# A change to a kernel

A Trainium2 kernel in raw Bass. Each change is traced through the code before it is run; then its result is given, and at the end why.

## The inputs

From the reference program:

~~~python
D_MODEL = 1024
BATCH = 1
SEQ = 512
DEPTH = 2
CHUNK = 64
N_META = 16
PAD_FRONT = 128 - N_META
Q_BLOCK = 128
NORM_EPS = 1e-6
NEG_INF = -1e30
A_HEADS = 8
A_DIM = 64
IDX_HEADS = 8
IDX_DIM = 64
IDX_SCALE = (IDX_DIM ** -0.5) * (IDX_HEADS ** -0.5)
TOPK_MAX = 256
B_HEADS = 4
B_DK = 64
B_DV = 128
GLA_GATE_RANK = 16
GLA_TAU = 16.0
C_HEADS = 4
C_DK = 64
C_DV = 128
ROPE_BASE = 10000.0
D_HEADS = 8
D_DIM = 64
REL_BUCKETS = 32
REL_MAX_DIST = 128
SPLIT_AB = (A_HEADS * A_DIM, A_HEADS * A_DIM, A_HEADS * A_DIM, A_HEADS * A_DIM,
            IDX_HEADS * IDX_DIM, IDX_DIM, IDX_HEADS,
            B_HEADS * B_DK, B_HEADS * B_DK, B_HEADS * B_DV, B_HEADS * B_DV, GLA_GATE_RANK)
SPLIT_CD = (C_HEADS * C_DK, C_HEADS * C_DK, C_HEADS * C_DV, C_HEADS * C_DV,
            D_HEADS * D_DIM, D_HEADS * D_DIM, D_HEADS * D_DIM, D_HEADS * D_DIM)
W_AB = sum(SPLIT_AB)
W_CD = sum(SPLIT_CD)
MIX_AB = A_HEADS * A_DIM + B_HEADS * B_DV
N_EVEN = (DEPTH + 1) // 2
def setup_inputs(seed=0):
    out = dict(first_inputs(seed))
    for name, value in second_inputs(seed + 1).items():
        if name != "x":
            out[name + "_2"] = value
    return out
def setup_inputs(seed=0):
    import zlib
    import numpy as np
    out = dict(_drawn_inputs(seed))
    spreads = {}
    factors = {'rel_bias': 6.849,
     'a_q_a_norm_2': 8.0,
     'a_kv_a_norm_2': 6.006,
     'a_q_head_norm_2': 8.0,
     'a_k_head_norm_2': 8.0,
     'ffn2_norm_2': 8.0,
     'a_pool_scale_2': 7.666}
    for name, (base, spread) in spreads.items():
        noise = np.random.default_rng([zlib.crc32(name.encode()), seed]).standard_normal(out[name].shape)
        drawn = base * np.exp(spread * noise) if base else spread * noise
        out[name] = __import__('jax').numpy.asarray(drawn.astype(out[name].dtype))
    for name, factor in factors.items():
        out[name] = (out[name] * factor).astype(out[name].dtype)
    return out
~~~

## The kernel

This version passes the check below. Parts that the changes do not touch are left out, as marked.

~~~python
import numpy as np
import concourse.bass as bass
from concourse import mybir
from contextlib import ExitStack
F32 = mybir.dt.float32
F32R = mybir.dt.float32r
BF16 = mybir.dt.bfloat16
ALU = mybir.AluOpType
ACT = mybir.ActivationFunctionType
AX = mybir.AxisListType
P = 128
D = 1024
KT = D // P
SEQ = 512
META = 16
T = SEQ + META
# ... lines 17 to 30 left out
LH = 4
# ... lines 32 to 45 left out
def shape_constants():
# ... lines 47 to 63 left out
    lg = np.log(1.0 - 2.0 ** (-5.0 - np.arange(LH)))
    out["decay"] = np.concatenate([np.where(same, np.exp(lg[h] * np.maximum(c - s, 0)), 0.0) for h in range(LH)], 1)
    out["chunk_tri"] = np.concatenate([same * 1.0] * 2, 1)
    i = np.arange(CH)
    out["xi"] = np.concatenate([np.exp(lg[2 * q + p // HD][:, None] * (i + 1)[None, :]) for q in range(2)], 1)
    out["zeta"] = np.stack([np.exp(lg[h] * (CH - 1 - p % CH)) for h in range(LH)], 1)
    out["zeta_meta"] = np.stack([np.exp(lg[h] * (META - 1 - np.minimum(p, META - 1))) for h in range(LH)], 1)
    out["chunk_decay"] = np.stack([np.exp(lg[2 * q + p // HD] * CH) for q in range(2)], 1)
    out["suffix"] = -1.0 * (s >= c)
    out["minus_one"] = -np.ones((P, P))
# ... lines 74 to 82 left out
    cd = ("decay", "xi", "zeta", "zeta_meta", "chunk_decay", "suffix", "not_before")
# ... lines 84 to 86 left out
    for n, a in out.items():
        i = 1 if n in cd else 2 if n in mla else 3 if n in turn else 0
# ... lines 89 to 116 left out
def weight_plan():
# ... lines 118 to 176 left out
    for q in range(D // BC):
        for part, ev in ((1, "DD"), (2, "DD"), (0, "DD")):
            blocks.append(Block(("c_w_in_2", 0), (0, D), [(part * D + q * BC, BC, 0)], ev))
# ... lines 180 to 213 left out
def program(nc, inp, const_in, buckets_in, out, bias_line):
    ctx = ExitStack()
    sems = {}
    def S(name):
        if name not in sems:
            sems[name] = ctx.enter_context(nc.semaphore(name))
        return sems[name]
    ps = ctx.enter_context(nc.psum_tensor("ps", [P, 8, 512], F32))
# ... lines 222 to 228 left out
    XA, XB = 16512, 20736
    K = [at("K0", 24960, [P, CONST_DATA[0].shape[1]]), None, None, None]
    gain = at("gain", 25600, [P, NROWS + 8])
    rstd = at("rstd", 25720, [P, T])
    tmp = at("tmp", 26248, [P, 2, T])
    rtok = at("rtok", 27304, [P, NT + 1])
    minus_r0 = at("minus_r0", 25472, [P, P], F32R)
    sum_high, sum_low = at("sum_high", 26248, [P, T], F32R), at("sum_low", 26776, [P, T], F32R)
    both_high, both_low = at("both_high", 28016, [P, SEQ], F32R), at("both_low", 28528, [P, SEQ], F32R)
    S0, GA, GB = 27312, 44760, 48984
    def const(name, c0=0, n=None, rows=P):
        pack, at_, width = CONST[name]
        return K[pack][0:rows, at_ + c0:at_ + (width if n is None else c0 + n)]
    ident = const("ident")
# ... lines 243 to 251 left out
    agT = at("agT", 34096, [P, 4, T])
# ... lines 253 to 282 left out
    weighed = at("weighed", XA, [P, 512])
    factors = at("factors", XA + 512, [P, 512])
    bm = at("bm", 17536, [P, 2, T])
    mx = at("mx", 37552, [P, 2 + 2 * HEADS, 1])
    lg = at("lg", 41840, [P, 2, T])
    pt_first = at("pt_first", 42896, [P, 2, 5 * P])
    pt = at("pt", XB, [P, 4, 5 * P])
# ... lines 290 to 372 left out
    xcols = slice(META, T)
    order = ["ab", "cd", "ffn0", "mla", "qlat", "kvlat", "ffn1", "ffn2", "conv", "ffn3"]
    LATE = ["ab", "cd", "ffn0", "mla", "ffn1", "ffn2", "conv", "ffn3"]
    LATE_GAIN = {"ab": ROW_AT["norm_g"], "cd": ROW_AT["norm_g"] + 8, "ffn0": NROWS, "mla": ROW_AT["mix_norm_2"], "ffn1": ROW_AT["ffn2_norm_2"],
# ... lines 377 to 382 left out
    tiles_before, roots_before = {}, {}
    tiles = roots = 0
    for i_, name in enumerate(order):
        tiles_before[name], roots_before[name] = (i_, tiles), roots
        tiles += {"qlat": 3, "kvlat": 2}.get(name, KT)
        roots += 2 if name == "ffn0" else 1
# ... lines 389 to 404 left out
        for c0, n, to in blk.cols:
# ... lines 406 to 409 left out
        c0, n, to = blk.cols[-1]
# ... lines 411 to 421 left out
    def seven_both(name, k):
# ... lines 423 to 426 left out
        return tparts[T_ORDER.index(name)][:, k, :, :].rearrange("p a c -> p (a c)")
    def seven_high_part(name, k):
        return seven_both(name, k)[:, 0, :] if name[0] == "B" else tparts[T_ORDER.index(name)][:, k, 0, :]
# ... lines 430 to 433 left out
    def seven_sums_dve(dve, b):
        n = SEVENS.index(b)
# ... lines 436 to 439 left out
    def seven_high(act, b):
        n = SEVENS.index(b)
# ... lines 442 to 456 left out
    def seven_pe(pe, b, f, first):
        u, n = BLOCKS[b].unit0, SEVENS.index(b)
        for j, (left, right) in enumerate(zip(LEFT, RIGHT)):
# ... lines 460 to 462 left out
            elif left in ("S2", "S4", "S3"):
                pe.wait_ge(S("gate_copy"), 3 * n + ("S2", "S4", "S3").index(left) + 1)
            elif left == "A22":
                pe.wait_ge(S("gate_mid"), n + 1)
            if first and right[0] == "T":
                pe.wait_ge(S("formed_low"), 4 * f + T_ORDER.index(right) + 1)
# ... lines 469 to 478 left out
    def seven_copy(act, b):
        n = SEVENS.index(b)
# ... lines 481 to 483 left out
    def seven_dve(dve, b, r):
        n, u = SEVENS.index(b), BLOCKS[b].unit0
        a, z = slice(0, QN), slice(QN, SEQ)
# ... lines 487 to 512 left out
    def formed_sums_dve(dve, f, names):
        b = lambda row, col: bf[:, QT * row - QT:QT * row, QN * col - QN:QN * col]
        t = lambda name: tsum[T_ORDER.index(name)][:, :, :]
        sums = {"T1": (b(1, 2), b(1, 1), 1), "T3": (b(2, 2), b(1, 2), 1), "T2": (b(2, 2), t("T1"), 1), "T4": (b(2, 1), t("T2"), 3)}
        for name in names:
            p0, p1, after = sums[name]
# ... lines 519 to 543 left out
    def split_first_high(act, h):
        ks = slice(4 * h, 4 * h + 4)
        act.wait_ge(S("raw_ready_0" if h else "raw_first"), 16)
        nc.scalar.activation(wh[:, 0, ks, :], raw[:, 0, ks, :], ACT.Copy).then_inc(S("weights_high" if h else "first_high"), 1)
    def split_low(pool, b):
# ... lines 549 to 555 left out
        for k0 in range(0, k, 2):
            if b == 0 and k0 % 4 == 0:
                pool.wait_ge(S("weights_high" if k0 else "first_high"), 1)
            ks = slice(k0, min(k, k0 + 2))
# ... lines 560 to 602 left out
                if h:
                    last.then_inc(S("unit_done"), 1)
    def unit_steps(pe, units, hi, lo):
        for b, i in units:
            wait_slot(pe, BLOCKS[b].unit0 + i)
            for k in range(BLOCKS[b].kts):
                if i == 0 and k % 2 == 0:
# ... lines 610 to 616 stand in the diff
            wait_slot(pe, blk.unit0 + i)
            for k in range(blk.kts):
                if i == 0 and k % 2 == 0:
                    pe.wait_ge(S("weights_low"), low_count(b, k))
# ... lines 621 to 627 stand in the diff
               "ffn2": evacs_before(FIRST["ffn2"], "D") - KT, "conv": evacs_before(FIRST["conv_in"], "D") - KT,
               "ffn3": evacs_before(FIRST["conv_out"], "D")}
    def late_src(name, m):
        return H[:, m, :] if name in ("ab", "cd") else H[:, m, META:T]
    def late_pair(name, m):
        return (NH1[:, m, :], NL1[:, m, :]) if name in ("ab", "cd") else (NH2[:, m, :], NL2[:, m, :])
    def late_square_at(name, m):
        return tmp[:, m % 2, 0:T] if name in ("ab", "cd") else ps[:, 6 + m % 2, :]
    def late_high(act, name, m):
        g = gain[:, LATE_GAIN[name] + m:LATE_GAIN[name] + m + 1]
        if name == "ab":
# ... lines 639 to 644 left out
    def late_square(act, name, m):
        if m >= 2:
            act.wait_ge(S("square_added"), tiles_before[name][1] + m - 1)
        if name == "ffn0":
# ... lines 649 to 651 left out
    def late_pair_act(act, name, q, b):
        late_high(act, name, 2 * q)
        if q:
            late_square(act, name, 2 * q - 1)
        if q < KT // 2 - 1:
            split_high(act, b)
            late_high(act, name, 2 * q + 1)
            late_square(act, name, 2 * q)
        else:
            late_high(act, name, KT - 1)
# ... lines 662 to 668 stand in the diff
        dve.wait_ge(S("norm_high"), tiles_before[name][1] + m + 1)
        nc.vector.scalar_tensor_tensor(out=lo, in0=late_src(name, m), scalar=g, in1=hi.bitcast(F32), op0=ALU.mult,
                                       op1=ALU.subtract).then_inc(S("norm_low"), 1)
    def late_add(dve, name, m):
        w = T if name in ("ab", "cd") else SEQ
        n = tiles_before[name][1] + m
        dve.wait_ge(S("square"), n + 1)
        if m:
            dve.wait_ge(S("square_added"), n)
            if name == "ffn0":
                nc.vector.tensor_tensor(both[:, :], ps[:, 4 + m % 2, :], both[:, :], ALU.add)
            ins = nc.vector.tensor_tensor(rstd[:, 0:w], late_square_at(name, m), rstd[:, 0:w], ALU.add)
            if name == "ffn0" and m == KT - 1:
                step(dve, ins)
                ins = nc.vector.scalar_tensor_tensor(out=both[:, :], in0=rstd[:, 0:SEQ], scalar=EPS, in1=both[:, :], op0=ALU.mult, op1=ALU.add)
            ins.then_inc(S("square_added"), 1)
        else:
            if name == "ffn0":
                nc.vector.tensor_copy(both[:, :], ps[:, 4, :])
            nc.vector.tensor_copy(rstd[:, 0:w], late_square_at(name, 0)).then_inc(S("square_added"), 1)
    def late_parts_act(act, name):
        w = T if name in ("ab", "cd") else SEQ
        act.wait_ge(S("square_added"), tiles_before[name][1] + KT)
        nc.scalar.activation(sum_high[:, 0:w], rstd[:, 0:w], ACT.Copy).then_inc(S("sum_high"), 1)
        if name == "ffn0":
            nc.scalar.activation(both_high[:, :], both[:, :], ACT.Copy).then_inc(S("sum_high"), 1)
# ... lines 695 to 718 stand in the diff
                    nc.tensor.matmul(ps[:, 5, :], minus_r0[:, :], part[:, :], start=x == 0, stop=x == 1)
            for x, part in enumerate((sum_high, sum_low)):
                last = nc.tensor.matmul(ps[:, 4, :], minus_r0[:, :], part[:, 0:SEQ], start=x == 0, stop=x == 1)
        last.then_inc(S("norm_summed"), 1)
    def late_root_act(act, name):
        i = tiles_before[name][0]
        act.wait_ge(S("norm_summed"), i + 1)
        if name in ("ab", "cd"):
            nc.scalar.activation(rtok[0:META, 0:1], ps[0:META, 4, 300:301], ACT.Sqrt, scale=-1.0 / D, bias=EPS)
            nc.scalar.activation(rtok[:, 1:NT + 1], ps[:, 4, 301:301 + NT], ACT.Sqrt, scale=-1.0 / D, bias=EPS)
            ins = nc.scalar.activation(halves(rstd[:, :], T), banks(4, T), ACT.Sqrt, scale=-1.0 / D, bias=EPS)
        else:
            if name == "ffn0":
                nc.scalar.activation(both[:, :], ps[:, 5, :], ACT.Sqrt, scale=-1.0 / D, bias=EPS * EPS).then_inc(S("norm_root"), 1)
            ins = nc.scalar.activation(rstd[:, 0:SEQ], ps[:, 4, :], ACT.Sqrt, scale=-1.0 / D, bias=EPS)
        ins.then_inc(S("norm_root"), 1)
    def late_scale_dve(dve, name):
        i = tiles_before[name][0]
        dve.wait_ge(S("norm_root"), roots_before[name] + 1)
        if name in ("ab", "cd"):
            nc.vector.reciprocal(rtok[0:META, 0:1], rtok[0:META, 0:1])
            nc.vector.reciprocal(rtok[:, 1:NT + 1], rtok[:, 1:NT + 1]).then_inc(S("parts_ready"), 1)
        w = T if name in ("ab", "cd") else SEQ
        if name == "ffn0":
            step(dve, nc.vector.reciprocal(both[:, :], both[:, :]))
            return
        step(dve, nc.vector.reciprocal(rstd[:, 0:w], rstd[:, 0:w]))
    def final_gain_dve(dve, m):
        step(dve, nc.vector.scalar_tensor_tensor(out=H[:, m, META:T], in0=H[:, m, META:T], scalar=gain[:, ROW_AT["final_g"] + m:ROW_AT["final_g"] + m + 1],
                                                 in1=rstd[:, 0:SEQ], op0=ALU.mult, op1=ALU.mult))
    def late_ready(pe, name):
        n = tiles_before[name][1]
# ... lines 751 to 757 left out
    def lat_act(act, m):
        n = tiles_before["qlat"][1] + m
        act.wait_ge(S("evac_dve"), UNITS[BLOCKS[FIRST["mla_in"]].unit0 + LAT_UNIT[m]][1])
        nc.scalar.activation(lath[:, m, :], lat_src(m), ACT.Copy, scale=lat_gain(m)).then_inc(S("norm_high"), 1)
        if m >= 2:
            act.wait_ge(S("square_added"), n - 1)
        nc.scalar.activation(tmp[:, m % 2, 0:SEQ], lat_src(m), ACT.Square).then_inc(S("square"), 1)
    def lat_dve(dve, m):
        n = tiles_before["qlat"][1] + m
# ... lines 767 to 771 left out
        if m in (0, 3):
            nc.vector.tensor_copy(acc, tmp[:, m % 2, 0:SEQ]).then_inc(S("square_added"), 1)
        else:
            dve.wait_ge(S("square_added"), n)
            nc.vector.tensor_tensor(acc, acc, tmp[:, m % 2, 0:SEQ], ALU.add).then_inc(S("square_added"), 1)
    def lat_sum_pe(pe):
        pe.wait_ge(S("square_added"), tiles_before["kvlat"][1] + 2)
        for which in range(2):
            for t in range(NT):
                last = nc.tensor.matmul(ps[:, 4, which * NT + t:which * NT + t + 1], lat_squares[:, which, t * P:(t + 1) * P], const("minus_one", 0, 1),
                                        start=True, stop=True)
            last.then_inc(S("norm_summed"), 1)
    def lat_root_act(act):
        act.wait_ge(S("norm_summed"), tiles_before["kvlat"][0] + 1)
# ... lines 786 to 791 left out
    def lat_ready(pe, m0):
        n = tiles_before["qlat"][1] + m0
# ... lines 794 to 798 left out
    def step(eng, ins):
        key = "dve_step" if eng is dve_e[0] else "act_step" if eng is act_e[0] else "pool_step"
        chain[key] = chain.get(key, 0) + 1
# ... lines 802 to 804 left out
    def tri_const(kind):
        return (lambda p_: const("chunk_tri")) if kind == "gla" else (lambda p_: const("decay", 256 * p_, 256))
# ... lines 807 to 809 left out
    def gate_mul(dve, tag, i, src, gate, tile, off=0):
# ... lines 811 to 821 left out
        ins.then_inc(S(tag + "_gated"), 1)
# ... lines 823 to 829 left out
    def gate_act(act, tag, i, tile0, tile, off=0):
        c0, n = token_tile(tile)
        c0 -= off
        act.wait_ge(S(tag + "_gated"), i + 1)
        t4 = tmp[:, i % 2, 0:4 * n].rearrange("p (q c) -> p q c", q=4)
        nc.scalar.activation(mixparts[tag](tile0)[0][:, :, c0:c0 + n], t4, ACT.Copy).then_inc(S(tag + "_mix_high"), 1)
    class Soft:
        def __init__(self, tag, tiles, q, k, v, width, scale, bias, off, lg, pt, weighed, factors, mx, gate, tile0, meta, banks, fill=None, between=None,
                     gate_ready=None, spare=None, one_bank=False, negated=False, pairs=False):
            self.tag, self.tiles, self.q, self.k, self.v = tag, tiles, q, k, v
            self.width, self.scale, self.bias, self.off, self.lg, self.pt = width, scale, bias, off, lg, pt
            self.weighed, self.factors, self.mx, self.gate, self.tile0, self.meta = weighed, factors, mx, gate, tile0, meta
# ... lines 842 to 847 stand in the diff
        def probs(self, i):
            return pt_first[:, i % 2, :] if i < self.skip else self.pt[:, i % 4, :]
        def probs_free(self, i):
            return i - 1 if i < self.skip else i - 3
        def sums(self, ti):
            return 2 + HEADS * (ti % 2)
        def tail_slots(self, ti):
# ... lines 855 to 871 left out
    def soft_pe(pe, A, ready):
        tg = A.tag
# ... lines 874 to 891 left out
        def turn(i):
# ... lines 893 to 901 left out
            if A.meta:
                last = nc.tensor.transpose(ps[0:META, A.meta_at, 0:n], A.lg[0:n, i % 2, 0:META], ident[0:n, 0:n])
            k0 = META if A.meta else 0
            for j in range(t):
                last = nc.tensor.transpose(ps[:, A.turn_at[i % len(A.turn_at)], j * P:j * P + n], A.lg[0:n, i % 2, k0 + j * P:k0 + (j + 1) * P], ident[0:n, 0:n])
            last.then_inc(S(tg + "_probs_turned"), 1)
        def values(i):
            t, h = A.steps[i]
            c0, n = token_tile(t)
            ti, p_ = i // HEADS, h // 2
            if i + 1 >= A.skip:
# ... lines 913 to 920 stand in the diff
                for y in range(2):
                    last = nc.tensor.matmul(ps[y * HD:(y + 1) * HD, A.out_at[ti % 2], p_ * P:p_ * P + n], A.v(kt, h + y), A.probs(i + y)[:, a0:a0 + n],
                                            start=(x == 0), stop=(x == len(kts) - 1))
                    if x == len(kts) - 1:
                        last.then_inc(S(tg + "_values"), 1)
        def spread(ti):
            c0, n = A.tail_slots(ti)
# ... lines 928 to 933 left out
            for p_ in range(4):
                last = nc.tensor.transpose(ps[:, A.spread_at, p_ * P:p_ * P + n], A.factors[0:n, p_ * P:(p_ + 1) * P], ident[0:n, 0:n])
# ... lines 936 to 952 left out
    def soft_dve(dve, A, ready):
        tg = A.tag
        ready(dve)
        N = len(A.steps)
        def logits(i):
# ... lines 958 to 965 left out
            if A.negated:
                nc.vector.tensor_tensor_reduce(out=A.lg[0:n, i % 2, 0:w], in0=A.flat(i)[0:n, 0:w], in1=b, scale=A.scale(t, n, h), scalar=BIG,
                                               op0=ALU.add, op1=ALU.min, accum_out=A.mx[0:n, i % 2, :]).then_inc(S(tg + "_logits"), 1)
                return
            if A.parts(i) == 1:
                o, z = A.lg[0:n, i % 2, 0:w], ps[0:n, s0, 0:w]
            else:
                o, z, b = halves(A.lg[0:n, i % 2, 0:w], w), ps[0:n, s0:s0 + 2, 0:w // 2], halves(b, w)
            nc.vector.scalar_tensor_tensor(out=o, in0=z, scalar=A.scale(t, n, h), in1=b, op0=ALU.mult, op1=ALU.add).then_inc(S(tg + "_logits"), 1)
            dve.wait_ge(S(tg + "_logits"), i + 1)
            nc.vector.tensor_reduce(A.mx[0:n, i % 2, :], A.lg[0:n, i % 2, 0:w], AX.X, ALU.max, negate=True).then_inc(S(tg + "_max"), 1)
# ... lines 977 to 983 left out
        def invert(ti):
            c0, n = A.tail_slots(ti)
            dve.wait_ge(S(tg + "_exp"), HEADS * ti + HEADS)
            r = A.mx[0:n, A.sums(ti):A.sums(ti) + HEADS, :]
            step(dve, nc.vector.reciprocal(r, r))
            nc.vector.tensor_copy(A.factors[0:n, :].rearrange("p (h e) -> p h e", h=HEADS), r.broadcast_to([n, HEADS, HD])).then_inc(S(tg + "_recip"), 1)
        def weigh(ti):
            c0, n = A.tail_slots(ti)
            dve.wait_ge(S(tg + "_spread"), ti + 1)
            w4 = A.weighed[:, 0:4 * n].rearrange("p (q c) -> p q c", q=4)
# ... lines 994 to 1000 left out
        def gated(ti):
# ... lines 1002 to 1006 left out
            w4 = A.weighed[:, 0:4 * n].rearrange("p (q c) -> p q c", q=4)
            s4 = ps[:, A.out_at[ti % 2], :].rearrange("p (q c) -> p q c", q=4)[:, :, 0:n]
            t4 = tmp[:, ti % 2, 0:4 * n].rearrange("p (q c) -> p q c", q=4)
            nc.vector.tensor_tensor(t4, s4, w4, ALU.mult).then_inc(S(tg + "_gated"), 1)
# ... lines 1011 to 1027 left out
        ti = len(A.tiles) - 1
# ... lines 1029 to 1032 left out
    def soft_act(act, A, ready):
        tg = A.tag
        ready(act)
        N = len(A.steps)
        def exps(i):
# ... lines 1038 to 1044 left out
            x = A.sums(ti) + h
            nc.scalar.activation(A.lg[0:n, i % 2, 0:w], A.lg[0:n, i % 2, 0:w], ACT.Exp, bias=A.mx[0:n, i % 2, :], scale=-1.0 if A.negated else 1.0,
                                 accum_out=A.mx[0:n, x, :]).then_inc(S(tg + "_exp"), 1)
# ... lines 1048 to 1099 left out
    def ffn_dve(dve, f):
        formed_sums_dve(dve, f, ("T1", "T3"))
        late_scale_dve(dve, f"ffn{f}")
        r = both[:, :] if f == 0 else rstd[:, 0:SEQ]
        for b0, t0, pairs in ffn_blocks(f):
# ... lines 1105 to 1132 left out
            for m in range(KT):
                if f == 0 and t0 == 0:
                    if m == 0:
                        dve.wait_ge(S("norm_root"), roots_before["ffn0"] + 2)
                        step(dve, nc.vector.reciprocal(rstd[:, 0:SEQ], rstd[:, 0:SEQ]))
# ... lines 1138 to 1148 left out
            if t0 == GROUPS[-1][0] and AFTER[f]:
                late_add(dve, AFTER[f], KT - 1)
                late_parts_dve(dve, AFTER[f])
    def ffn_pe(pe, f):
        n2, l2, g2, gl2 = (lambda m: NH2[:, m, :]), (lambda m: NL2[:, m, :]), (lambda m: GH[:, m, :]), (lambda m: GL[:, m, :])
        for b0, t0, pairs in ffn_blocks(f):
            first = t0 == 0
            for j in range(2 * pairs):
                if BLOCKS[b0 + j].form == "S":
                    seven_pe(pe, b0 + j, f, first and t0 + j == SEVEN_FROM)
                    continue
# ... lines 1160 to 1177 left out
    def mla_between(eng, i):
        if eng is act_e[0] and i == 2:
            split_high(eng, P_OUT + 3)
        if i - 1 in MLA_ENDS:
            u = 4 + MLA_ENDS.index(i - 1)
# ... lines 1183 to 1186 left out
    mla = Soft("mla", [1, 2, 3, 4], lambda h, c0, n: qtT[0:MQK, h, c0:c0 + n], lambda h, c0, n: ktT[0:MQK, h, c0:c0 + n],
               lambda kt, h: kvtok[:, kt - 1, h * P + HD:(h + 1) * P], lambda t: P * t, lambda t, n, h: qroot[0:n, t - 1, h:h + 1],
               lambda dve, i, t, h, n, w: const("causal", SEQ - P * t, w), META, mlg, mpt, mweighed, mfactors, mmx, None, 4, False, ((0, 1), (4, 6), None, (5, 7)),
# ... lines 1190 to 1293 left out
    def rope_tables_dve(dve):
# ... lines 1295 to 1299 left out
        for which, tab in ((0, qtab), (1, ktab)):
            for x, (name, g0) in enumerate((("mcos", HD), ("msin", HD + half), ("mcos", HD + half), ("msin", HD))):
                ins = nc.vector.tensor_tensor(tab[:, x, :, :], const(name).rearrange("p (t e) -> p t e", t=NT),
# ... lines 1303 to 1343 left out
    def pool_dve(dve, g):
# ... lines 1345 to 1352 left out
        step(dve, nc.vector.tensor_tensor(src[:, 0:16], src[:, 0:16], const("pool_head", 16 * g, 16), ALU.mult))
# ... lines 1354 to 1365 left out
    def second_dve(dve):
# ... lines 1367 to 1369 left out
        def in_evict(x):
            u = BLOCKS[M_IN].unit0 + x
            n = ROPE if x == 3 else P
            dst = kr[:, :] if x == 3 else ut[:, x - 6, :] if x >= 6 else lat_src(LAT_UNIT.index(x))
            dve.wait_ge(S("unit_done"), u + 1)
            nc.vector.tensor_tensor(dst, ps[0:n, bank_of(u), :], rstd[0:n, 0:SEQ], ALU.mult).then_inc(S("evac_dve"), 1)
        for x in range(6):
            in_evict(x)
            if x in LAT_UNIT:
                lat_dve(dve, LAT_UNIT.index(x))
# ... lines 1380 to 1407 left out
        nc.vector.tensor_tensor(rsq[:, :], rstd[:, 0:SEQ], rstd[:, 0:SEQ], ALU.mult)
        step(dve, nc.vector.memset(cu[:, :, 0:2], 0.0))
        for q in range(4):
# ... lines 1411 to 1416 left out
            for i in range(2):
# ... lines 1418 to 1429 left out
                step(dve, nc.vector.tensor_tensor(cy[:, i, :], cy[:, i, :], rstd[:, 0:SEQ], ALU.mult))
# ... lines 1431 to 1445 left out
    def second_pe(pe):
# ... lines 1447 to 1458 left out
        pe.wait_ge(S("norm_low"), tiles_before["kvlat"][1] + 2)
# ... lines 1460 to 1560 left out
    def dsa_between(eng, i):
# ... lines 1562 to 1567 left out
                if end == i - 2 and dsa_units[n] == (OG - 1, 1):
                    split_high(eng, OG + 1)
            elif end == i - 1:
                dsa_evict_dve(eng, n)
        if eng is dve_e[0] and i == 7:
            eng.wait_ge(S("unit_done"), BLOCKS[ag[-1][0]].unit0 + ag[-1][1] + 1)
            step(eng, nc.vector.memset(pt[:, :, 4 * P:5 * P], 0.0))
    dsa = Soft("dsa", [0, 1, 2, 3, 4],
# ... lines 1576 to 1582 stand in the diff
            pe_e[0].wait_ge(S("evac_dve"), evacs_before(FIRST["out_dsa"], "D"))
    def units_of(name):
        b = FIRST[name]
        n = {"aq": 2, "ak": 2, "av": 2, "ag": 2, "bv": 2, "bg": 2, "iq": 2}.get(name, 1)
        return [(b + q, i) for q in range(n) for i in range(len(BLOCKS[b].evac))]
    PAIRS = HEADS // 2
    def strip_of(h, at_, n, w):
        a = strip[0:n, h, T - 1 - at_:T - at_]
# ... lines 1591 to 1605 left out
    def index_pe(pe, steps):
        pe.wait_ge(S("evac_act"), evacs_before(FIRST["bv"], "A"))
        pe.wait_ge(S("evac_dve"), 1)
        for n in range(NT * PAIRS):
# ... lines 1610 to 1613 left out
            for x in range(2):
                for h in range(2):
                    r = slice(h * HD, h * HD + HD)
# ... lines 1617 to 1725 left out
    def ab_act(act, b, i):
# ... lines 1727 to 1740 left out
        elif name in ("ag", "bg"):
            g = {"ag": agT, "bg": bgT}[name][:, m, :]
# ... lines 1743 to 1746 left out
    def ab_dve(dve, b, i):
# ... lines 1748 to 1753 left out
        if name == "aq":
            c = slice(m % 2 * halfT, (m % 2 + 1) * halfT)
            nc.vector.scalar_tensor_tensor(out=aqT[:, m // 2, c], in0=ps[:, bank_of(u), 0:halfT], scalar=HD ** -0.5, in1=rstd[:, c],
                                           op0=ALU.mult, op1=ALU.mult).then_inc(S("evac_dve"), 1)
            return
        if name == "ak":
            c = slice(m % 2 * halfT, (m % 2 + 1) * halfT)
            nc.vector.tensor_tensor(akT[:, m // 2, c], ps[:, bank_of(u), 0:halfT], rstd[:, c], ALU.mult).then_inc(S("evac_dve"), 1)
            return
        n = 40 if name == "narrow" and i else P
        dst = (baw[:, :] if i else ikT[:, :]) if name == "narrow" else {"bq": bqT, "bk": bkT, "bg": bgT, "ag": agT}[name][:, m, :]
        nc.vector.scalar_tensor_tensor(out=halves(dst, T), in0=banks(bank_of(u), T, n), scalar=HD ** -0.5 if name == "bq" else 1.0,
                                       in1=halves(rstd[0:n, :], T), op0=ALU.mult, op1=ALU.mult).then_inc(S("evac_dve"), 1)
    def cd_name(b):
        return [n for n in ("cq", "ck", "cv", "cg", "dk", "dq0", "dv0", "dg0", "dq1", "dv1", "dg1", "out_ret") if FIRST[n] <= b][-1]
    def cd_act(act, b, i):
        name = cd_name(b)
        u = BLOCKS[b].unit0 + i
        if name in ("cv", "dv0", "dv1"):
            n = token_tile(i)[1]
            act.wait_ge(S("unit_done"), u + 1)
            act.wait_ge(S("parts_ready"), 2 if name[0] in "cd" else 1)
# ... lines 1776 to 1783 left out
    def cd_dve(dve, b, i):
# ... lines 1785 to 1792 left out
        elif name in ("ck", "dk"):
            dst = {"ck": ckT, "dk": dkT}[name][:, 2 * (b - FIRST[name]) + i, :]
            nc.vector.scalar_tensor_tensor(out=halves(dst, T), in0=banks(bank_of(u), T), scalar=HD ** -0.5 if name == "ck" else 1.0,
                                           in1=halves(rstd[:, :], T), op0=ALU.mult, op1=ALU.mult).then_inc(S("evac_dve"), 1)
        else:
            dst, m = {"cq": (cqT, 0), "cg": (cgT, 2 * (b - FIRST["cg"])), "dq0": (dqT, 0), "dq1": (dqT, 2), "dg0": (dgT, 0), "dg1": (dgT, 2)}[name]
            nc.vector.scalar_tensor_tensor(out=dst[:, m + i, :], in0=ps[:, bank_of(u), :], scalar=HD ** -0.5 if name in ("dq0", "dq1") else 1.0,
                                           in1=rstd[:, META:T], op0=ALU.mult, op1=ALU.mult).then_inc(S("evac_dve"), 1)
# ... lines 1801 to 1809 left out
    def rotate_pe(pe):
        pe.wait_ge(S("evac_dve"), evacs_before(FIRST["cv"], "D"))
        for i in range(4):
            if i == 3:
                pe.wait_ge(S("rotated_read"), 2)
            if i < 2:
                last = nc.tensor.matmul(ps[:, 4 + i, :], const("rot"), cqT[:, i, :], start=True, stop=True)
            else:
                for h in range(2):
                    last = nc.tensor.matmul(ps[:, 6 - 2 * (i % 2) + h, 0:halfT], const("rot"), ckT[:, i - 2, h * halfT:(h + 1) * halfT], start=True, stop=True)
            last.then_inc(S("rotated"), 1)
    def rotate_dve(dve, i):
# ... lines 1822 to 1827 left out
        if i < 2:
            ins = nc.vector.tensor_tensor(t0, ps[:, 4 + i, :], const("sin")[:, META:T], ALU.mult)
        else:
            ins = nc.vector.tensor_tensor(halves(t0, T), banks(6 - 2 * (i % 2), T), halves(const("sin"), T), ALU.mult)
        ins.then_inc(S("rotated_read"), 1)
        dve.wait_ge(S("rotated_read"), i + 1)
        step(dve, nc.vector.tensor_tensor(tmp[:, 1, 0:w], x[:, p_, :], const("cos")[:, T - w:T], ALU.mult))
        nc.vector.tensor_tensor(x[:, p_, :], t0, tmp[:, 1, 0:w], ALU.add).then_inc(S("rotary_done"), 1)
    def decayed_dve(dve):
        dve.wait_ge(S("rotary_done"), 4)
        for p_ in range(2):
            xi = const("xi", p_ * CH, CH).rearrange("p (a i) -> p a i", a=1).broadcast_to([P, 8, CH])
# ... lines 1840 to 1859 left out
    ret = Linear("ret", cqx, cqT, ckT, ckT, kh1, cv, tri_const("ret"), lambda p_, c: const("chunk_decay", p_, 1), state1, att1, ob1, stat1, cgT,
# ... lines 1861 to 1873 left out
    def keys_act(act, L):
        for t in range(NT + 1):
            n = token_tile(t)[1]
            act.wait_ge(S(L.tag + "_keys_turned"), t + 1)
            if L.zeta:
                for h in range(LH):
                    z = const("zeta" if t else "zeta_meta", h, 1, n)
# ... lines 1881 to 1884 left out
    def lin_turn(pe, L, t):
# ... lines 1886 to 1888 left out
        if k:
            pe.wait_ge(S(L.tag + "_gated"), k)
# ... lines 1891 to 1893 left out
    def lin_pe(pe, L, steps):
        tg = L.tag
        pe.wait_ge(S(tg + "_keys_out"), NT + 1)
        def begin(i):
# ... lines 1898 to 1900 left out
            if k >= 0:
                if k:
                    pe.wait_ge(S(tg + "_att_out"), k)
                for h in range(2):
                    r = slice(h * HD, h * HD + HD)
# ... lines 1906 to 1909 left out
            if p_ and t - L.tiles_off >= 2:
                pe.wait_ge(S(tg + "_gated"), t - L.tiles_off - 1)
# ... lines 1912 to 1920 left out
        for i in range(L.first, NL_):
# ... lines 1922 to 1936 left out
            for ci in range(2 if t else 0):
                pe.wait_ge(S(tg + "_state"), state_of(i, ci))
                x0 = c0 - L.off + ci * CH
                for h in range(2):
                    r = slice(h * HD, h * HD + HD)
# ... lines 1942 to 1961 left out
        tg = L.tag
# ... lines 1963 to 2003 left out
        tg = L.tag
# ... lines 2005 to 2036 left out
    def sb_rows(n):
        p, h, part = sb_task(n)
        return slice(h * HD, h * HD + META) if part == 3 else slice(0, P)
    def sb_pe(pe, steps):
        def z(f):
            p = f // 2
            for g in range(2):
                part = 2 * (f % 2) + g
# ... lines 2045 to 2048 left out
                tiles = ((4, 0, 128), (3, 128, 256)) if part == 0 else ((3 - part, 0, TASK_AT[part][1] - TASK_AT[part][0]),)
                for i, at_, w in tiles:
                    k0, kn = token_tile(i)
                    for h in range(2):
                        r = slice(h * HD, h * HD + HD)
                        rows = slice(h * HD, h * HD + META) if part == 3 else slice(0, P)
                        last = nc.tensor.matmul(ps[rows, 2 * g + h, at_:at_ + w], dkT[r, p, k0:k0 + kn], dqT[r, p, SEQ - w:SEQ],
                                                start=at_ == 0, stop=True, skip_group_check=True)
                        if part == 3:
                            last.then_inc(S("sb_z"), 1)
                if part == 3:
                    continue
# ... lines 2061 to 2064 left out
        def sums(f, between):
            for j in range(4):
# ... lines 2067 to 2070 left out
                p, h, part = sb_task(n)
                if part == 3:
                    continue
                a, b = SOFT_AT[part]
# ... lines 2075 to 2078 left out
                if part == 0:
                    nc.tensor.matmul(o[:, 256:384], minus_r[:, :], soft_hi[:, h, 0:P], start=False, stop=False, skip_group_check=True)
                    last = nc.tensor.matmul(o[:, 256:384], minus_r[:, :], soft_lo[:, h, P:2 * P], start=False, stop=True, skip_group_check=True)
                elif part == 1:
                    pe.wait_ge(S("sb_later"), 6 * p + h + 1)
                    last = nc.tensor.matmul(o[:, 128:384], const("minus_one"), later[:, h, 640:896], start=False, stop=True, skip_group_check=True)
                else:
                    pe.wait_ge(S("sb_later"), 6 * p + 2 + h + 1)
                    last = nc.tensor.matmul(o[:, 128:512], const("minus_one"), later[:, h, 128:512], start=False, stop=True, skip_group_check=True)
# ... lines 2088 to 2092 left out
            for x in (0, 256):
                for h in range(2):
# ... lines 2095 to 2097 left out
                    nc.tensor.matmul(ps[r, 2 + h, x:x + 256], const("suffix")[r, r], soft[r, h, a + x:a + x + 256], start=False, stop=False, skip_group_check=True)
            pe.wait_ge(S("sb_later"), 6 * p + 6)
            for x in (0, 256):
                for h in range(2):
                    r = sb_rows(4 * f + 2 + h)
                    last = nc.tensor.matmul(ps[r, 2 + h, x:x + 256], const("minus_one", 0, META), later[:, h, a + x:a + x + 256], start=False, stop=True, skip_group_check=True)
# ... lines 2104 to 2116 left out
        for f in range(PHASES):
# ... lines 2118 to 2127 left out
            sooner, between = SB_SOONER.get(f, (0, 0))
# ... lines 2129 to 2132 left out
            sums(f, between)
# ... lines 2134 to 2138 left out
    def sb_dve(dve):
        def negative(n):
            p, h, part = sb_task(n)
            a, b = SOFT_AT[part]
# ... lines 2143 to 2146 left out
        def softplus(n):
            p, h, part = sb_task(n)
            a, b = SOFT_AT[part]
# ... lines 2150 to 2152 left out
        def carry(f, part, h):
            dve.wait_ge(S("sb_soft"), 4 * f + 2 * (part % 2) + h + 1)
            if part == 0:
                ins = nc.vector.tensor_tensor(later[:, h, 640:896], soft[:, h, 256:512], soft[:, h, 0:256], ALU.add)
            elif part == 1:
# ... lines 2158 to 2163 left out
        def low(n):
            p, h, part = sb_task(n)
            a, b = SOFT_AT[part]
            dve.wait_ge(S("sb_soft_high"), 3 * (n // 8) * 2 + n % 8 + 1)
            dve.wait_ge(S("sb_later"), 6 * p + 2 * part + h + 1)
# ... lines 2169 to 2175 left out
        for f in range(PHASES):
            for j in range(4):
                negative(4 * f + j)
            if f == 0:
# ... lines 2180 to 2185 left out
                nc.vector.tensor_copy(suffix_r[:, :], const("suffix"))
                ins = nc.vector.tensor_copy(minus_r[:, :], const("minus_one"))
# ... lines 2188 to 2205 left out
    def sb_act(act):
        def weights(n):
            p, h, part = sb_task(n)
            a, b = TASK_AT[part]
            kn = META if part == 3 else P
# ... lines 2211 to 2214 left out
        def soft_of(n):
            p, h, part = sb_task(n)
            return soft[sb_rows(n), h, SOFT_AT[part][0]:SOFT_AT[part][1]]
# ... lines 2218 to 2223 left out
        def high_soft(n):
            p, h, part = sb_task(n)
            a, b = SOFT_AT[part]
# ... lines 2227 to 2258 left out
    def out_tail_dve(dve, b0, wide, after):
# ... lines 2260 to 2274 left out
        late_parts_dve(dve, after)
# ... lines 2276 to 2311 left out
    def _(pool):
        for b in range(OG + 1):
            split_low(pool, b)
        for i in range(HEADS, 5 * HEADS):
# ... lines 2316 to 2327 left out
            if i in (9, 13, 17, 23):
                split_low(pool, OG + 1 + (9, 13, 17, 23).index(i))
# ... lines 2330 to 2333 left out
    def _(act):
# ... lines 2335 to 2350 left out
        late_high(act, "ab", 0)
        late_high(act, "ab", 1)
        split_first_high(act, 1)
        late_high(act, "ab", 2)
        late_high(act, "ab", 3)
        split_high(act, 1)
        for m in range(4, KT):
            late_high(act, "ab", m)
        act.wait_ge(S("bias_line_ps"), 1)
        nc.scalar.activation(line[:, 0:512], ps[0:HEADS, 5, :], ACT.Copy).then_inc(S("bias_rows"), 1)
# ... lines 2361 to 2367 stand in the diff
        late_root_act(act, "ab")
        ab_act(act, FIRST["narrow"], 0)
        ab_act(act, FIRST["narrow"], 1)
        index_act(act)
        for b in range(FIRST["bv"], FIRST["aq"]):
            if b == FIRST["bv"] + 1:
                keys_act(act, gla)
            for i in range(3 if b == FIRST["bv"] else 0, len(BLOCKS[b].evac)):
# ... lines 2376 to 2384 left out
        out_tail_act(act, OG + 4, "cd")
        late_root_act(act, "cd")
# ... lines 2387 to 2393 left out
        out_tail_act(act, C_OUT, "ffn0")
        second_act(act)
    @block.vector
    def _(dve):
# ... lines 2398 to 2404 left out
            dve.wait_ge(S("turned_in"), 2 * t + 2)
            nc.vector.tensor_copy(H[:, 0:4, META + t * P:META + (t + 1) * P], ps[:, 4 + (2 * t + 1) % 4, :].rearrange("p (k n) -> p k n", k=4)).then_inc(S("h_done"), 1)
        dve.wait_ge(S("gain_turned"), 1)
        nc.vector.tensor_copy(gain[:, 0:NROWS], ps[:, 0, 0:NROWS]).then_inc(S("gain_done"), 1)
        t = NT - 1
        nc.vector.tensor_copy(H[:, 4:8, META + t * P:META + (t + 1) * P], ps[:, 4 + (2 * t + 2) % 4, :].rearrange("p (k n) -> p k n", k=4)).then_inc(S("h_done"), 1)
        for m in range(KT):
# ... lines 2412 to 2422 stand in the diff
        index_dve(dve)
        nc.vector.memset(av[:, 0, :], 0.0).then_inc(S("av_zero"), 1)
        for n, _ in enumerate(topk_steps(dve, (0, 1))):
            if n == BG_ROUNDS[0]:
                ab_dve(dve, FIRST["bg"], 0)
            if n == BG_ROUNDS[1]:
                ab_dve(dve, FIRST["bg"], 1)
# ... lines 2430 to 2444 left out
        out_tail_dve(dve, OG + 4, True, "cd")
        late_scale_dve(dve, "cd")
        dve.wait_ge(S("side_in"), 64)
        nc.vector.tensor_copy(ident16[:, :], ident)
        nc.vector.tensor_copy(mask16[:, :], const("not_before")).then_inc(S("mask_in"), 1)
# ... lines 2450 to 2458 left out
        out_tail_dve(dve, C_OUT, False, "ffn0")
        second_dve(dve)
    @block.tensor
    def _(pe):
# ... lines 2463 to 2489 left out
        ready = late_ready(pe, "ab")
# ... lines 2491 to 2498 left out
        late_sum_pe(pe, "ab")
        gemm(pe, FIRST["narrow"], n1, l1)
        pe.wait_ge(S("bias_rows"), 2)
        pe.wait_ge(S("norm_root"), roots_before["ab"] + 1)
        index_pe(pe, unit_steps(pe, bq + bk, n1, l1))
        for b in range(FIRST["bv"], FIRST["aq"]):
            if b == FIRST["bv"] + 1:
# ... lines 2506 to 2510 left out
                continue
# ... lines 2512 to 2537 left out
        for b in range(C0, FIRST["dq0"]):
# ... lines 2539 to 2541 left out
            elif b == FIRST["cg"]:
# ... lines 2543 to 2547 left out
                continue
# ... lines 2549 to 2551 left out
            gemm(pe, b, hi, lo, late_ready(pe, "cd") if b == C0 else None, "cd" if b == C0 else None)
# ... lines 2553 to 2566 left out
def kernel(**inputs):
# ... lines 2568 to 2580 left out
    with program(nc, inp, [inp[f"const{i}"] for i in range(4)], inp["buckets"], out, bias_line):
# ... lines 2582 to 2584 left out
~~~

## The check

Each version is built for the chip and then run in the instruction-level simulator with its race detector on. The run must end, and the outputs must be finite and agree with the reference within bounds. A version can fail by a data race, a semaphore race, a deadlock, NaN or inf, wrong values, a read of memory that it has not written, or a refusal by the build. The simulator fills memory that was never written with NaN and refuses most reads of bytes that still belong to an earlier tile.

## Change 1, to the kernel above

~~~diff
--- before.py
+++ after.py
@@ -610,7 +610,7 @@
                     pe.wait_ge(S("weights_low"), low_count(b, k))
                 gemm_k(pe, b, i, k, hi, lo)
                 yield
-    SUMS_AT = {"cd": (1, 3), "ffn0": (1, KT - 1)}
+    SUMS_AT = {"cd": (1, 5), "ffn0": (1, KT - 1)}
     def gemm(pe, b, hi, lo, ready=None, sums=None):
         blk = BLOCKS[b]
         for i in range(len(blk.evac)):
@@ -621,7 +621,7 @@
                 if i == 0 and ready:
                     ready(k)
                 gemm_k(pe, b, i, k, hi, lo)
-                if sums and (i, k) == SUMS_AT.get(sums, (0, KT - 1)):
+                if sums and (i, k) == SUMS_AT.get(sums, (1, 3)):
                     late_sum_pe(pe, sums)
     H_READY = {"cd": evacs_before(FIRST["out_dsa"], "D"), "ffn0": evacs_before(FIRST["out_sb"], "D"),
                "mla": evacs_before(FIRST["mla_in"], "D") - KT, "ffn1": evacs_before(FIRST["mla_out"], "D"),
@@ -662,7 +662,8 @@
             split_high(act, b)
             late_square(act, name, KT - 2)
             late_square(act, name, KT - 1)
-            late_parts_act(act, name)
+            if name != "ab":
+                late_parts_act(act, name)
     def late_low(dve, name, m):
         g = gain[:, LATE_GAIN[name] + m:LATE_GAIN[name] + m + 1]
         hi, lo = late_pair(name, m)
@@ -695,24 +696,29 @@
     def late_parts_dve(dve, name):
         w = T if name in ("ab", "cd") else SEQ
         n = sums_before(name)
-        if name == "ab":
-            nc.vector.tensor_copy(minus_r0[:, :], const("minus_one"))
         dve.wait_ge(S("sum_high"), n + 1)
         nc.vector.tensor_tensor(sum_low[:, 0:w], rstd[:, 0:w], sum_high[:, 0:w].bitcast(F32), ALU.subtract).then_inc(S("sum_low"), 1)
         if name == "ffn0":
             dve.wait_ge(S("sum_high"), n + 2)
             nc.vector.tensor_tensor(both_low[:, :], both[:, :], both_high[:, :].bitcast(F32), ALU.subtract).then_inc(S("sum_low"), 1)
     def sums_before(name):
-        return LATE.index(name) + (LATE.index(name) > LATE.index("ffn0"))
+        return LATE.index(name) - 1 + (LATE.index(name) > LATE.index("ffn0"))
     def late_sum_pe(pe, name):
-        pe.wait_ge(S("sum_low"), sums_before(name) + (2 if name == "ffn0" else 1))
+        if name == "ab":
+            pe.wait_ge(S("square_added"), tiles_before[name][1] + KT)
+        else:
+            pe.wait_ge(S("sum_low"), sums_before(name) + (2 if name == "ffn0" else 1))
         if name in ("ab", "cd"):
             for t in range(NT + 1):
                 c0, n = token_tile(t)
                 nc.tensor.matmul(ps[0:n, 4, 300 + t:301 + t], rstd[:, c0:c0 + n], const("minus_one", 0, 1), start=True, stop=True)
             for h in range(2):
+                cs = slice(h * (T // 2), (h + 1) * (T // 2))
+                if name == "ab":
+                    last = nc.tensor.matmul(ps[:, 4 + h, 0:T // 2], const("minus_one"), rstd[:, cs], start=True, stop=True)
+                    continue
                 for x, part in enumerate((sum_high, sum_low)):
-                    last = nc.tensor.matmul(ps[:, 4 + h, 0:T // 2], minus_r0[:, :], part[:, h * (T // 2):(h + 1) * (T // 2)], start=x == 0, stop=x == 1)
+                    last = nc.tensor.matmul(ps[:, 4 + h, 0:T // 2], minus_r0[:, :], part[:, cs], start=x == 0, stop=x == 1)
         else:
             if name == "ffn0":
                 for x, part in enumerate((both_high, both_low)):
@@ -842,6 +848,7 @@
             self.score_at, self.turn_at, self.meta_at, self.out_at = banks
             self.fill, self.between, self.gate_ready, self.spare = fill, between, gate_ready, spare
             self.one_bank, self.negated, self.pairs = one_bank, negated, pairs
+            self.out_deep = len(set(self.out_at))
             self.skip = HEADS * meta
             self.steps = [(t, h) for t in tiles for h in range(HEADS)]
             self.spread_at = self.meta_at if meta else self.turn_at[0]
@@ -913,8 +920,8 @@
                 pe.wait_ge(S(tg + "_turned_out"), i + 2 - A.skip)
             if A.meta:
                 pe.wait_ge(S(tg + "_meta_out"), i + 2)
-            if h == 0 and ti >= 2:
-                pe.wait_ge(S(tg + "_gated"), ti - 1)
+            if h == 0 and ti >= A.out_deep:
+                pe.wait_ge(S(tg + "_gated"), ti + 1 - A.out_deep)
             kts = ([0] if A.meta else []) + list(range(1, t + 1))
             for x, kt in enumerate(kts):
                 a0 = 4 * P if kt == 0 else (kt - 1) * P
@@ -1576,7 +1583,7 @@
                lambda h, c0, n: aqT[(h % 2) * HD:(h % 2) * HD + HD, h // 2, c0:c0 + n],
                lambda h, c0, n: akT[(h % 2) * HD:(h % 2) * HD + HD, h // 2, c0:c0 + n],
                lambda kt, h: av[:, kt, h * HD:(h + 1) * HD],
-               lambda t: META + P * t, lambda t, n, h: -1.0, None, 0, lg, pt, weighed, factors, mx, agT, 0, True, ((0, 5), (2,), 3, (4, 7)),
+               lambda t: META + P * t, lambda t, n, h: -1.0, None, 0, lg, pt, weighed, factors, mx, agT, 0, True, ((0, 5), (2, 7), 3, (4, 4)),
                None, dsa_between, lambda e: e.wait_ge(S("gate_silu"), 8), lambda i: dsa_spare(i), negated=True, pairs=True)
     def dsa_spare(i):
         if i == 4 * HEADS:
@@ -2361,7 +2368,6 @@
         nc.scalar.activation(line[:, 512:BIAS_SPAN], ps[0:HEADS, 6, 0:BIAS_SPAN - 512], ACT.Copy).then_inc(S("bias_rows"), 1)
         for m in range(KT):
             late_square(act, "ab", m)
-        late_parts_act(act, "ab")
         for b in range(2):
             for i in range(2):
                 ab_act(act, b, i)
@@ -2412,11 +2418,11 @@
             late_low(dve, "ab", m)
         for m in range(KT):
             late_add(dve, "ab", m)
-        late_parts_dve(dve, "ab")
         dve.wait_ge(S("gain_done"), 1)
         g1, g2 = ROW_AT["final_g"], ROW_AT["ffn1_norm_2"]
         step(dve, nc.vector.tensor_tensor(gain[:, NROWS:NROWS + KT], gain[:, g1:g1 + KT], gain[:, g2:g2 + KT], ALU.mult))
         late_scale_dve(dve, "ab")
+        nc.vector.tensor_copy(minus_r0[:, :], const("minus_one"))
         dve.wait_ge(S("parts_ready"), 1)
         ab_dve(dve, FIRST["narrow"], 0)
         ab_dve(dve, FIRST["narrow"], 1)
~~~

### Trace

1. The hunks, in order.
 - `SUMS_AT["cd"]` goes from (1, 3) to (1, 5). The default goes from (0, KT-1) to (1, 3).
 - `late_pair_act` skips `late_parts_act` for "ab".
 - `late_parts_dve` loses the `minus_r0` copy, and `sums_before` drops by one.
 - `late_sum_pe` for "ab" waits on `square_added` and multiplies `rstd` by `const("minus_one")` into banks 4 and 5.
 - `Soft` gains `out_deep`, and `values` waits on `_gated` by that depth.
 - dsa banks: turn (2,) becomes (2, 7), out (4, 7) becomes (4, 4).
 - ACT drops `late_parts_act(act, "ab")`. DVE drops `late_parts_dve(dve, "ab")` and copies `minus_r0` after `late_scale_dve`.

2. Default sum position. `gemm` calls `late_sum_pe` when `(i, k)` equals the tuple, with `i in range(len(blk.evac))`. Can (1, 3) fail to occur? It needs two units in the block. Unit 1's slot must also not need unit 0's eviction, because `in_evict` multiplies by `rstd`, which is ready only after the sum. For "cd" and "ffn0" the passing code already uses i = 1. The plan's visible blocks are BC columns wide, and `cd_dve` stores at `2 * (b - FIRST[name]) + i`, so those have two units. The callers for "mla", "ffn1" and the others are left out, as is `bank_of`. For "cd", k = 5 is below KT = 8, so the call is met once.

3. Semaphore counts for the parts. Increments of `sum_high` now come from cd (1), ffn0 (2, 3), mla (4), and so on. `sums_before("cd")` = 1 - 1 = 0, wait 1. ffn0: 2 - 1 = 1, waits 2 and 3. mla: 3 - 1 + 1 = 3, wait 4. ffn1: 5. `sum_low` has the same numbers, with PE waiting 1 + 2 = 3 for ffn0. `sums_before("ab")` = -1, but neither "ab" parts function nor the "ab" branch of the sum uses it now. The counts agree.

4. The new "ab" sum. PE waits `square_added >= 0 + 8`. `late_add` increments once per m = 0..7, the last after `rstd[:, 0:528]` is final. Both operands are fp32: `rstd` [128, 264] moving, minus_one [128, 128] stationary. The output is 264 fp32 columns in bank 4, then in bank 5, within 512. The token sums sit at bank 4 columns 300 to 304, disjoint from 0:264, and each group is one matmul with `start=True`. Clearing written-bits leaves earlier data intact, as the Trainium skill's PSUM page says ("Only bits are cleared"). The result keeps the sign -1 that `scale=-1.0 / D` expects. Precision does not fall below the split form.

5. Does dropping the `sum_low` wait lose an order on banks 4 and 5? Bank 5 is read by the ACT copy to `line[:, 0:512]`, and bank 6 by the next. Both precede `late_square(act, "ab", m)` on ACT. The squares feed `S("square")`, then DVE's `late_add`, then `square_added`. The Trainium skill's tensor page calls the ACT queue strict FIFO, and the old chain through `sum_high` leaned on the same in-order queue. The DVE copies of H from banks 4, 5 and 7 come before `late_add` on DVE. That closes the banks.

6. `rstd` overwritten by `late_root_act`: it waits `norm_summed >= 1`, incremented by the last matmul, and matmuls complete in order. DVE's old read of `rstd` for `sum_low` is gone. `late_scale_dve` waits `norm_root`. The removed parts used words 26248 to 27304, which is `tmp`. Nothing printed for "ab" reads them.

7. `minus_r0`, words 25472 to 25600, ends where `gain` starts. Who reads it first? The "cd" branch of `late_sum_pe`, after `sum_low >= 1`, which DVE raises long after the copy in its own queue. "ab" no longer reads it. The copy sits after `late_scale_dve` and shares no bytes with it. Its input was already read by PE. Closed.

8. dsa banks. Width is 16 + 128t: at most 400 for t <= 3, and 528 for t = 4. Scores use 0 and 1, and for t = 4 also 5 and 6. Turns use 2 and 7, meta 3, outputs 4. All are disjoint. A turn of t = 4 is 4 * 128 = 512 columns, one bank. The writer indexes `A.turn_at[i % len(A.turn_at)]`, and mla already runs with two entries (4, 6), so two-entry turning exists. The turned reader and the turn-bank wait are left out.

9. Can a projection unit still sit in bank 7? Tile 0 has t = 0, so `for j in range(t)` is empty. The first bank-7 turn is i = 9; before, the first bank-7 write was `values(8)`. At i == 7 DVE waits for the last ag `unit_done`, and `dsa_between` evicts at `end == i - 1`. Turn 9 needs exp 9, hence logits 9 on DVE, which come later in that queue. The exact eviction trips are left out, but the printed ones lie ahead of it. At the far end, `values(38)` waits `turned_out >= 38 + 2 - 8 = 32`, all turned steps, so a later user of bank 7 finds it read.

10. Output depth. `len(set((4, 4)))` = 1. At i = 8, ti = 1, the wait is `gated >= 1 + 1 - 1 = 1`, so tile 0 was read from bank 4. At i = 16 it is 2, at i = 32 it is 4. mla has depth 2, so `ti >= 2` waits `ti - 1` as before. No overwrite race remains.

11. Can that wait close a cycle? `gated(ti - 1)` on DVE needs `weigh`, hence PE's `spread(ti - 1)`, hence `_recip`, hence exp 8*ti. PE must therefore issue `spread(ti - 1)` before `values(8 * ti)`, and DVE must reach `gated(ti - 1)` without needing scores that PE issues after it. Exp 8*ti is the last step of tile ti - 1 and is already needed by that tile's last values, so the data allows it. The interleaving loops of `soft_pe` and `soft_dve` are left out. The printed lines show no cycle and no proof against one. This stays the main exposure.

12. Weighing. Counts, banks and buffer lifetimes close. The riskiest new access is the reuse of bank 4 by each tile, closed against a race by `pe.wait_ge(S(tg + "_gated"), ti + 1 - A.out_deep)`. If there is a failure, the likeliest is a deadlock from that wait meeting the order of `spread`, with the default sum position second. Neither is shown by the code, so the forecast is a pass.

Verdict before the run: it passes the check (chance of passing: 66 in 100).

### Result

The version passed the check. It also gave the right result on a Trainium2 chip.

## Why change 1 passed

A near version read memory that it had not written, or went out of bounds:

~~~text
RuntimeError: Attempt to read data for sbuf tensor minus_r0_58 (id: 15) accessed memory that's uninitialized
~~~

From that version to this one:

~~~diff
--- before.py
+++ after.py
@@ -714,6 +714,10 @@
                 nc.tensor.matmul(ps[0:n, 4, 300 + t:301 + t], rstd[:, c0:c0 + n], const("minus_one", 0, 1), start=True, stop=True)
             for h in range(2):
+                cs = slice(h * (T // 2), (h + 1) * (T // 2))
+                if name == "ab":
+                    last = nc.tensor.matmul(ps[:, 4 + h, 0:T // 2], const("minus_one"), rstd[:, cs], start=True, stop=True)
+                    continue
                 for x, part in enumerate((sum_high, sum_low)):
-                    last = nc.tensor.matmul(ps[:, 4 + h, 0:T // 2], minus_r0[:, :], part[:, h * (T // 2):(h + 1) * (T // 2)], start=x == 0, stop=x == 1)
+                    last = nc.tensor.matmul(ps[:, 4 + h, 0:T // 2], minus_r0[:, :], part[:, cs], start=x == 0, stop=x == 1)
         else:
             if name == "ffn0":
~~~

The weak place is the late write of `minus_r0`. The change puts `nc.vector.tensor_copy(minus_r0[:, :], const("minus_one"))` after `late_scale_dve(dve, "ab")`. That call waits for `norm_root`, which ACT raises only after `norm_summed`, and PE raises that at the end of `late_sum_pe(pe, "ab")`. So PE's "ab" sum always runs before the copy. It is safe only because the new branch multiplies `rstd[:, cs]` by `const("minus_one")` and then executes `continue`, skipping `minus_r0`.

The near version lacks that branch. Its "ab" sum falls into the `sum_high`, `sum_low` loop with `minus_r0[:, :]` as the stationary operand, hence the message about uninitialized `minus_r0_58`. `late_parts_act(act, "ab")` is gone too, so for "ab" nothing printed forms the parts either.

The first remaining reader of `minus_r0` is "cd". It waits for `sum_low` at 0 + 1, raised by DVE later in the same queue than the copy. The old kernel copied `minus_r0` inside `late_parts_dve` before raising that semaphore.

The deciding rule, that bytes must be written before they are read, comes from the message and the stated check. In bank 4 of dsa, the wait `ti + 1 - A.out_deep` keeps tile reuse ordered.

The trace in hindsight. The forecast was right. Steps 4 and 7 decided it: "ab" takes its sum from `const("minus_one")`, and "cd" is the first reader of `minus_r0` after the copy. Recounted: `sum_high` waits 1, 2, 3, 4, 5; `minus_r0` words 25472 to 25600; bank 4 waits 1, 2 and 4 at i = 8, 16 and 32; `values(38)` waits 32. The pass settles in the simulator the doubts of step 2 on the default sum position and of step 11 on a cycle. Both rested on left-out callers and loops, as did part of step 9 on evictions. Step 8's banks 1 and 6 for scores rest on left-out lines.

To carry over. When a change moves a compute instruction's write of a constant behind a chain of waits, walk that chain back and check that no instruction feeding it still reads the constant, and that the next reader waits on something that shows the write done, such as what a compute instruction or a drain of the same queue raises after the write.
